# A change to a kernel

A Trainium2 kernel in Tile. Each change is traced through the code before it is run; then its result is given, and at the end why.

## The inputs

From the reference program:

~~~python
D_MODEL = 1024
BATCH = 1
SEQ = 1024
DEPTH = 1
EPS = 1e-6
CHUNK = 64
GLA_HEADS = 4
GLA_DK = 128
GLA_DV = 256
GLA_QK = GLA_HEADS * GLA_DK
GLA_V = GLA_HEADS * GLA_DV
GLA_GATE_RANK = 16
GLA_GATE_TEMP = 16.0
RET_HEADS = 4
RET_DK = 256
RET_DV = 512
RET_QK = RET_HEADS * RET_DK
RET_V = RET_HEADS * RET_DV
ROPE_BASE = 10000.0
IN_SPLITS = (GLA_QK, GLA_QK, GLA_V, GLA_V, GLA_GATE_RANK, RET_QK, RET_QK, RET_V, RET_V, D_MODEL, D_MODEL)
D_IN = sum(IN_SPLITS)
N_GROUPS = 4
EXPERTS_PER_GROUP = 8
N_EXPERTS = N_GROUPS * EXPERTS_PER_GROUP
TOP_K_IN_GROUP = 2
EXPERT_HIDDEN = 512
EXPERT_BLOCK = 128
kernel_name = "hybrid_gla_retnet_hmoe_block"
_drawn_inputs = setup_inputs
def setup_inputs(seed: int = 0) -> dict:
    key = jax.random.key(seed)
    ks = jax.random.split(key, 24)
    f32 = jnp.float32
    def nrm(k, shape, scale):
        return jax.random.normal(k, shape, f32) * scale
    x = jax.random.normal(ks[0], (BATCH, SEQ, D_MODEL), f32)
    offsets = jax.random.randint(ks[1], (BATCH, 1), 0, 512)
    positions = (jnp.arange(SEQ, dtype=jnp.int32)[None, :] + offsets).astype(jnp.int32)
    return {
        "x": x,
        "positions": positions,
        "norm_mix_w": 1.0 + nrm(ks[2], (DEPTH, D_MODEL), 0.02),
        "w_in": nrm(ks[3], (DEPTH, D_MODEL, D_IN), D_MODEL ** -0.5),
        "gla_gk_up": nrm(ks[4], (DEPTH, GLA_GATE_RANK, GLA_QK), GLA_GATE_RANK ** -0.5),
        "gla_gk_bias": nrm(ks[5], (DEPTH, GLA_QK), 0.1),
        "gla_norm_w": 1.0 + nrm(ks[6], (DEPTH, GLA_DV), 0.02),
        "w_branch_gla": nrm(ks[7], (DEPTH, GLA_V, D_MODEL), GLA_V ** -0.5),
        "ret_norm_w": 1.0 + nrm(ks[8], (DEPTH, RET_V), 0.02),
        "w_branch_ret": nrm(ks[9], (DEPTH, RET_V, D_MODEL), RET_V ** -0.5),
        "w_out": nrm(ks[10], (DEPTH, D_MODEL, D_MODEL), D_MODEL ** -0.5),
        "norm_ffn_w": 1.0 + nrm(ks[11], (DEPTH, D_MODEL), 0.02),
        "router_group_w": nrm(ks[12], (DEPTH, D_MODEL, N_GROUPS), D_MODEL ** -0.5),
        "router_group_b": nrm(ks[13], (DEPTH, N_GROUPS), 0.01),
        "router_expert_w": nrm(ks[14], (DEPTH, N_GROUPS, D_MODEL, EXPERTS_PER_GROUP), D_MODEL ** -0.5),
        "router_expert_b": nrm(ks[15], (DEPTH, N_GROUPS, EXPERTS_PER_GROUP), 0.01),
        "expert_w_gate": nrm(ks[16], (DEPTH, N_EXPERTS, D_MODEL, EXPERT_HIDDEN), D_MODEL ** -0.5),
        "expert_w_up": nrm(ks[17], (DEPTH, N_EXPERTS, D_MODEL, EXPERT_HIDDEN), D_MODEL ** -0.5),
        "expert_w_down": nrm(ks[18], (DEPTH, N_EXPERTS, EXPERT_HIDDEN, D_MODEL), EXPERT_HIDDEN ** -0.5),
        "norm_final_w": 1.0 + nrm(ks[19], (D_MODEL,), 0.02),
    }
def setup_inputs(seed=0):
    import zlib
    import numpy as np
    out = dict(_drawn_inputs(seed))
    spreads = {}
    factors = {'gla_norm_w': 11.023,
     'ret_norm_w': 13.012,
     'router_group_b': 20.84,
     'router_expert_b': 15.628,
     'norm_final_w': 8.027,
     'norm_ffn_w': 3.246}
    for name, (base, spread) in spreads.items():
        noise = np.random.default_rng([zlib.crc32(name.encode()), seed]).standard_normal(out[name].shape)
        drawn = base * np.exp(spread * noise) if base else spread * noise
        out[name] = __import__('jax').numpy.asarray(drawn.astype(out[name].dtype))
    for name, factor in factors.items():
        out[name] = (out[name] * factor).astype(out[name].dtype)
    return out
~~~

## The kernel

This version passes the check below. Parts that the changes do not touch are left out, as marked.

~~~python
import numpy as np
import concourse.bass as bass
import concourse.tile as tile
from concourse import mybir
from concourse.bass import ds
import concourse._compat as _compat
def _warn_once_fixed(msg, *args, **kwargs):
    kwargs.pop("level", None)
_compat.warn_once_per_call_stack = _warn_once_fixed
_compat.log.warn_once_per_call_stack = _warn_once_fixed
bass.log.warn_once_per_call_stack = _warn_once_fixed
F32 = mybir.dt.float32
F32R = mybir.dt.float32r
BF16 = mybir.dt.bfloat16
I32 = mybir.dt.int32
AF = mybir.ActivationFunctionType
OP = mybir.AluOpType
AX = mybir.AxisListType
EPS = 1e-6
D = 1024
SEQ = 1024
HALF = 512
NEXP = 32
OFF_GQ, OFF_GK, OFF_GV, OFF_GG, OFF_GD = 0, 512, 1024, 2048, 3072
OFF_RQ, OFF_RK, OFF_RV, OFF_RG = 3088, 4112, 5136, 7184
OFF_MA, OFF_MB = 9232, 10256
GUARD = -60.0
BIG = 3.0e38
NSLOT = 36
NRAW = 5
CAP = 112
_COLS = {}
_W = 0
# ... lines 34 to 37 left out
CONST_W = _W
def _const_table():
    t = np.zeros((128, CONST_W), np.float32)
    def put(name, a):
        o, w = _COLS[name]
        t[:, o:o + w] = np.asarray(a, np.float64).reshape(128, w).astype(np.float32)
# ... lines 44 to 61 left out
TWO_PI = (6.283203125, -1.7818063497543335e-05, 2.430840251310684e-10)
PI = float(np.float32(np.pi))
STEPS = []
def STEP(tc, name):
    STEPS.append((tc.nc.next_id(), name))
def hybrid_block(tc, a, out, dbg=None):
    nc = tc.nc
    ACT, DVE, PE, POOL, SP = nc.scalar, nc.vector, nc.tensor, nc.gpsimd, nc.sync
# ... lines 70 to 88 left out
    consts = top.enter_context(tc.tile_pool(name="consts", bufs=1))
    psum = top.enter_context(tc.tile_pool(name="psum", bufs=8, space=bass.MemoryType.PSUM))
    wraw = top.enter_context(tc.tile_pool(name="wraw", bufs=2))
    wsp = top.enter_context(tc.tile_pool(name="wsp", bufs=2))
    small = top.enter_context(tc.tile_pool(name="small", bufs=2))
    def bank(shape=(128, 512), dt=F32):
        return psum.tile(list(shape), dt, name="bank", tag="bank")
    def rsqrt(dst, src, n, p=128):
        t = small.tile([128, 16], I32, name="rs_i", tag="rs_i")[:p, :n]
        y = small.tile([128, 16], F32, name="rs_y", tag="rs_y")[:p, :n]
        b = small.tile([128, 16], F32, name="rs_b", tag="rs_b")[:p, :n]
        DVE.tensor_scalar(t, src.bitcast(I32), 1, None, op0=OP.logical_shift_right)
        DVE.tensor_scalar(y.bitcast(I32), t, -1, 0x5f3759df, op0=OP.mult, op1=OP.add)
        for i in range(3):
            DVE.tensor_mul(b, y, y)
            DVE.scalar_tensor_tensor(b, b, -0.5, src, op0=OP.mult, op1=OP.mult)
            DVE.scalar_tensor_tensor(dst if i == 2 else y, b, 1.5, y, op0=OP.add, op1=OP.mult)
    def split(hi, lo, src, scale=None):
        if scale is None:
            ACT.copy(hi, src)
            DVE.tensor_sub(lo, src, hi.bitcast(F32))
        else:
            ACT.activation(hi, src, AF.Copy, scale=scale)
            DVE.scalar_tensor_tensor(lo, src, scale, hi.bitcast(F32), op0=OP.mult, op1=OP.subtract)
    class Acc:
        def __init__(self, ps, n):
            self.ps, self.n, self.i = ps, n, 0
        def add(self, lh, ll, rh, rl):
            for l, r in ((lh, rh), (lh, rl), (ll, rh)):
                PE.matmul(self.ps, l, r, start=self.i == 0, stop=self.i == 3 * self.n - 1)
                self.i += 1
    def load_w(src, kt, n, swap=False):
        raw = wraw.tile([128, kt, n], F32, name="w_raw", tag="w_raw")
        SP.dma_start(raw, src)
        if swap:
            hi = wsp.tile([128, kt, 2, n // 2], F32R, name="w_hi", tag="w_hi")
            lo = wsp.tile([128, kt, 2, n // 2], F32R, name="w_lo", tag="w_lo")
# ... lines 126 to 129 left out
        else:
            hi = wsp.tile([128, kt, n], F32R, name="w_hi", tag="w_hi")
            lo = wsp.tile([128, kt, n], F32R, name="w_lo", tag="w_lo")
# ... lines 133 to 136 left out
    ypool = top.enter_context(tc.tile_pool(name="ypool", bufs=8))
    rsm = top.enter_context(tc.tile_pool(name="rsm", bufs=1))
    upool = top.enter_context(tc.tile_pool(name="upool", bufs=4))
    mixers = contextlib.ExitStack()
    trig = mixers.enter_context(tc.tile_pool(name="trig", bufs=1))
    slots = mixers.enter_context(tc.tile_pool(name="slots", bufs=NSLOT))
    def slot(shape=(128, 512), dt=F32):
        return slots.tile(list(shape), dt, name="slot", tag="slot")
# ... lines 145 to 147 left out
    ct = consts.tile([128, CONST_W], F32, name="ct")
    SP.dma_start(ct, a["consts"])
    def C(name):
        o, w = _COLS[name]
        return ct[:, o:o + w]
# ... lines 153 to 158 left out
    def column(eng, name, src, n):
        t = consts.tile([128, n], F32, name=name)
        eng.dma_start(t, src.rearrange("(n p) -> p n", p=128))
        return t
    nmix = column(SP, "nmix", a["norm_mix_w"][0], 8)
    gkb = column(POOL, "gkb", a["gla_gk_bias"][0], 4)
    gku = consts.tile([16, 512], F32, name="gku")
# ... lines 166 to 169 left out
    wr = consts.tile([128, 8, 36], F32, name="wr")
# ... lines 171 to 173 left out
    rb = consts.tile([128, 36], F32, name="rb")
# ... lines 175 to 178 left out
    strict_b = consts.tile([128, 128], BF16, name="strict_b")
    DVE.tensor_copy(strict_b, C("strict"))
    ones_b = consts.tile([128, 128], BF16, name="ones_b")
    DVE.memset(ones_b, 1.0)
    s_gla = consts.tile([128, 4, 256], F32, name="s_gla")
    E_all = consts.tile([128, 2, 8, 32], F32, name="E_all")
    rk_all = consts.tile([128, 8, 2], F32, name="rk_all")
    rows_v = consts.tile([128, 8, 2, 2], F32, name="rows_v")
    DVE.tensor_copy(rows_v[:, :, :, 0], desth)
    DVE.tensor_copy(rows_v[:, :, :, 1], destl)
    wts_v = consts.tile([128, 8, 2, 3], BF16, name="wts_v")
    rows_b = consts.tile([128, 8, 2, 2, 32], BF16, name="rows_b")
    wts_b = consts.tile([128, 8, 2, 3, 32], BF16, name="wts_b")
    avs = consts.tile([128, 8, 2, CAP], BF16, name="avs")
    base = consts.tile([128, 32], F32, name="base")
    DVE.memset(base, 0.0)
    flag_i = consts.tile([1, 2], I32, name="flag_i")
# ... lines 196 to 198 left out
    def sq_sum(dst, src, cols):
        j = small.tile([128, 512], BF16, name="junk", tag="junk")[:src.shape[0], :cols]
        ACT.activation(j, src, AF.Square, accum_out=dst)
    def rms_tail(rstd, s2, n, p=128):
        ss = small.tile([128, 16], F32, name="ss")
        DVE.tensor_add(ss[:p, :n], s2[:p, :n, 0], s2[:p, :n, 1])
        DVE.tensor_scalar(ss[:p, :n], ss[:p, :n], 1.0 / D, EPS, op0=OP.mult, op1=OP.add)
        rsqrt(rstd[:p, :n], ss[:p, :n], n, p)
    class Half:
        def __init__(self, half):
            self.half, self.tok0 = half, HALF * half
            self.kept = {}
            self.x = x_t[:, 4 * half:4 * half + 4, :]
        def load_x(self):
            if self.half == 0:
                self.xn = x0
                return
            self.xn = [[slot(), slot()] for t in range(4)]
            for t in range(4):
                for c in range(2):
                    SP.dma_start(self.xn[t][c], self.x[:, t, 512 * c:512 * c + 512])
        def norm_x(self, t):
            s2 = small.tile([128, 4, 2], F32, name="s2")
            rstd = small.tile([128, 16], F32, name="rstd")
            for c in range(2):
                sq_sum(s2[:, 0, c:c + 1], self.xn[t][c], 512)
            rms_tail(rstd, s2, 1)
            for c in range(2):
                DVE.tensor_scalar(self.xn[t][c], self.xn[t][c], rstd[:, 0:1], None, op0=OP.mult)
        def turn_tile(self, ps, k, t):
            PE.transpose(ps[:, 128 * t:128 * t + 128], self.xn[t][k // 4][:, 128 * (k % 4):128 * (k % 4) + 128], ident)
        def turn_out(self, ps, k):
            if k % 4 == 0:
                self.ut = [upool.tile([128, 4, HALF], F32R, name=n, tag="big") for n in ("uh", "ul")]
            hi, lo = (z[:, k % 4, :] for z in self.ut)
            split(hi, lo, ps, nmix[:, k:k + 1])
            self.uh.append(hi)
            self.ul.append(lo)
        def start_x(self):
            self.uh, self.ul = [], []
            banks = [bank() for k in range(8)]
            for t in range(4):
                self.norm_x(t)
                for k in range(8):
                    self.turn_tile(banks[k], k, t)
            for k in range(8):
                self.turn_out(banks[k], k)
        def turn_x(self):
            self.uh, self.ul = [], []
            for k in range(8):
                ps = bank()
                for t in range(4):
                    self.turn_tile(ps, k, t)
                self.turn_out(ps, k)
        def feat(self, w, c0):
            ps = bank()
            acc = Acc(ps, 8)
            for k in range(8):
                acc.add(w[0][:, k, c0:c0 + 128], w[1][:, k, c0:c0 + 128], self.uh[k], self.ul[k])
            return ps
        def toks(self, w, part, accs):
            if part == 0:
                accs[:] = [Acc(bank(), 8) for t in range(4)]
            for t in range(4):
                for k in range(4):
                    s = slice(128 * t, 128 * t + 128)
                    accs[t].add(self.uh[4 * part + k][:, s], self.ul[4 * part + k][:, s], w[0][:, k, :], w[1][:, k, :])
        def gate(self, w, i, c, keep=False):
            for j in range(2):
                ps = self.feat(w, 128 * j)
                s = slot()
                ACT.activation(s, ps, AF.Sigmoid)
                if keep:
                    self.kept[2 * c + j] = s
                else:
                    SP.dma_start(sm_d[i][:, 2 * c + j, :], s)
        def decay_in(self, w):
            ps = self.feat(w, 0)
            self.gd = slot((16, 512))
            ACT.copy(self.gd, ps[0:16, :])
        def decay_a(self):
            self.la, self.es = [], []
            for h in range(4):
                ps = bank()
                PE.matmul(ps, gku[:, 128 * h:128 * h + 128], self.gd, start=True, stop=True)
                l, e = slot(), slot()
                DVE.tensor_scalar(l, ps, gkb[:, h:h + 1], 0.0, op0=OP.add, op1=OP.min)
                ACT.activation(e, ps, AF.Abs, bias=gkb[:, h:h + 1])
                self.la.append(l)
                self.es.append(e)
            for h in range(4):
                ACT.activation(self.es[h], self.es[h], AF.Exp, scale=-1.0)
        def decay_b(self):
            self.mn = small.tile([128, 4], F32, name="mn")
            for h in range(4):
                e, l = self.es[h], self.la[h]
                ACT.activation(e, e, AF.Ln, bias=1.0)
                DVE.tensor_sub(l, l, e)
                SP.dma_start(la_d[:, h, :], l)
                DVE.tensor_tensor_scan(e, C("reset"), l, 0.0, op0=OP.mult, op1=OP.add)
                DVE.tensor_reduce(self.mn[:, h:h + 1], e.rearrange("p (c i) -> p c i", c=4)[:, :, 127], axis=AX.X, op=OP.min)
        def decay_c(self):
            self.ep, self.en = [], []
            self.el = small.tile([128, 4, 4], F32, name="el")
# ... lines 303 to 310 left out
            mn1 = small.tile([128, 1], F32, name="mn1")
            DVE.tensor_reduce(mn1, self.mn, axis=AX.X, op=OP.min)
            self.mn1 = mn1
        def decay_d(self):
            ps = bank()
            PE.transpose(ps[0:1, 0:128], self.mn1, ident)
            mn2 = small.tile([1, 2], F32, name="mn2")
            DVE.tensor_reduce(mn2[:, 0:1], ps[0:1, 0:128], axis=AX.X, op=OP.min)
            DVE.tensor_scalar(mn2[:, 1:2], mn2[:, 0:1], 16.0 * GUARD, None, op0=OP.is_lt)
            DVE.tensor_copy(flag_i[:, self.half:self.half + 1], mn2[:, 1:2])
        def gla_q(self, w, pair):
            self.qt = []
            for j in range(2):
                ps = self.feat(w, 128 * j)
                q = self.ep[2 * pair + j]
                DVE.scalar_tensor_tensor(q, ps, 128.0 ** -0.5, q, op0=OP.mult, op1=OP.mult)
                self.qt.append(q)
        def gla_k(self, w, pair):
            self.kt = []
            for j in range(2):
                ps = self.feat(w, 128 * j)
                k = self.en[2 * pair + j]
                DVE.tensor_mul(k, ps, k)
                self.kt.append(k)
        def gla_v(self, w, part):
            if part == 0:
                self.accs = []
            self.toks(w, part, self.accs)
            if part == 1:
                self.v = []
                for t in range(4):
                    s = slot((128, 2, 256))
                    ACT.copy(s.rearrange("p j d -> p (j d)"), self.accs[t].ps)
                    self.v.append(s)
        def gla_g(self, w, part, pair):
            if part == 0:
                self.accs = []
            self.toks(w, part, self.accs)
            if part == 1:
                self.gg = getattr(self, "gg", {})
                for t in range(4):
                    s = slot((128, 2, 256))
                    ACT.activation(s.rearrange("p j d -> p (j d)"), self.accs[t].ps, AF.Silu)
                    self.gg[pair, t] = s
        def gla_scores(self):
            self.sc, self.kk = [], []
            for j in range(2):
                q, k = self.qt[j], self.kt[j]
                ps = bank((128, 4, 128))
                for c in range(4):
                    PE.matmul(ps[:, c, :], k[:, 128 * c:128 * c + 128], q[:, 128 * c:128 * c + 128], start=True, stop=True)
                sc = slot((128, 4, 128))
                DVE.tensor_mul(sc, ps, mask[:, None, :].broadcast_to([128, 4, 128]))
# ... lines 364 to 370 left out
        def gla_chunk(self, c, pair):
            half = self.half
            first = half == 0 and c == 0
            last = half == 1 and c == 3
            self.og = getattr(self, "og", {})
            po = bank((128, 2, 256))
            so = slot((128, 2, 256))
            self.og[pair, c] = so
            for j in range(2):
                h = 2 * pair + j
                vc = self.v[c][:, j, :]
                PE.matmul(po[:, j, :], self.sc[j][:, c, :], vc, start=True, stop=first)
                if not first:
                    PE.matmul(po[:, j, :], self.qt[j][:, 128 * c:128 * c + 128], s_gla[:, h, :], start=False, stop=True)
                if not last:
                    pu = bank((128, 256))
                    PE.matmul(pu, self.kk[j][:, c, :], vc, start=True, stop=True)
                    el = self.el[:, h, c:c + 1]
                    if first:
                        DVE.tensor_scalar(s_gla[:, h, :], pu, el, None, op0=OP.mult)
                    else:
                        tmp = small.tile([128, 256], F32, name="s_tmp", tag="s_tmp")
                        DVE.tensor_add(tmp, pu, s_gla[:, h, :])
                        DVE.tensor_scalar(s_gla[:, h, :], tmp, el, None, op0=OP.mult)
            ACT.copy(so, po)
        def gla_exact(self):
            half = self.half
            flag = nc.values_load(flag_i[0:1, half:half + 1], min_val=0, max_val=1)
            with tc.If(flag > 0):
                ones = small.tile([128, 1], F32, name="ones_f")
                DVE.memset(ones, 1.0)
                def room(dt=F32):
                    return ypool.tile([128, HALF], dt, name="yb", tag="yb")
                def feats(c0):
                    ps = bank()
                    for k in range(8):
                        w, u = room(), room()
                        SP.dma_start(w[:, :128], w_in[:, k, c0:c0 + 128])
                        DVE.tensor_add(u, self.uh[k].bitcast(F32), self.ul[k].bitcast(F32))
                        PE.matmul(ps, w[:, :128], u, start=k == 0, stop=k == 7)
                    return ps
                for h in range(4):
                    q, k, al = room(), room(), room()
# ... lines 414 to 422 left out
                    with tc.For_i(0, 256, n) as i:
                        s0 = small.tile([128, n], F32, name="s0")
# ... lines 425 to 428 left out
                        s1 = small.tile([128, n], F32, name="s1")
                        ps = bank((128, 4, n))
                        for u in range(n):
                            vb, kv = room(), room()
                            SP.dma_start(vb, vt_d[ds(i + (256 * h + u), 1), :].broadcast_to([128, HALF]))
                            DVE.tensor_mul(kv, k, vb)
                            DVE.tensor_tensor_scan(vb, al, kv, s0[:, u:u + 1], op0=OP.mult, op1=OP.add)
                            DVE.tensor_copy(s1[:, u:u + 1], vb[:, HALF - 1:HALF])
                            DVE.tensor_mul(kv, vb, q)
                            for t in range(4):
                                PE.matmul(ps[:, t, u:u + 1], kv[:, 128 * t:128 * t + 128], ones, start=True, stop=True)
                        ob = small.tile([128, 4, n], F32, name="ob")
                        ACT.copy(ob, ps)
# ... lines 442 to 448 left out
        def gla_norm(self, pair):
            ss = small.tile([128, 16], F32, name="ss")[:, :8]
            rstd = small.tile([128, 16], F32, name="rstd")[:, :8]
            for t in range(4):
                for j in range(2):
                    sq_sum(ss[:, 2 * t + j:2 * t + j + 1], self.og[pair, t][:, j, :], 256)
            DVE.tensor_scalar(ss, ss, 1.0 / 256, EPS, op0=OP.mult, op1=OP.add)
            rsqrt(rstd, ss, 8)
            for t in range(4):
                for j in range(2):
                    o = self.og[pair, t][:, j, :]
                    DVE.scalar_tensor_tensor(o, o, rstd[:, 2 * t + j:2 * t + j + 1], self.gg[pair, t][:, j, :],
                                             op0=OP.mult, op1=OP.mult)
        def gla_turn(self, pair):
            if pair == 0:
                self.gh, self.gl = [], []
            for j in range(2):
                for f in range(2):
                    ps = bank()
                    for t in range(4):
                        PE.transpose(ps[:, 128 * t:128 * t + 128], self.og[pair, t][:, j, 128 * f:128 * f + 128], ident)
                    hi, lo = slot(dt=F32R), slot(dt=F32R)
                    split(hi, lo, ps, gnw[:, f:f + 1])
                    self.gh.append(hi)
                    self.gl.append(lo)
        def gla_y(self, w, c):
            for j in range(2):
                s = slot()
                SP.dma_start(s, sm_d[0][:, 2 * c + j, :])
                ps = bank()
                acc = Acc(ps, 8)
                for k in range(8):
                    acc.add(w[0][:, k, 128 * j:128 * j + 128], w[1][:, k, 128 * j:128 * j + 128], self.gh[k], self.gl[k])
                DVE.tensor_mul(s, s, ps)
                SP.dma_start(ma_d[:, 2 * c + j, :], s)
        def angles(self):
# ... lines 485 to 488 left out
            DVE.tensor_copy(n_, pos_i)
            DVE.tensor_scalar(ang, n_, C("theta"), None, op0=OP.mult)
            MG = 1.5 * 2.0 ** 23
            DVE.tensor_scalar(n_, ang, 1.0 / (2.0 * np.pi), MG, op0=OP.mult, op1=OP.add)
            DVE.tensor_scalar(n_, n_, MG, None, op0=OP.subtract)
            DVE.tensor_scalar(nh, n_, MG * 2048, None, op0=OP.add)
            DVE.tensor_scalar(nh, nh, MG * 2048, None, op0=OP.subtract)
            DVE.tensor_sub(nl, n_, nh)
            for i, c in enumerate(TWO_PI[:2]):
                DVE.scalar_tensor_tensor(r, nh, -c, ang if i == 0 else r, op0=OP.mult, op1=OP.add)
                DVE.scalar_tensor_tensor(r, nl, -c, r, op0=OP.mult, op1=OP.add)
            DVE.scalar_tensor_tensor(r, n_, -TWO_PI[2], r, op0=OP.mult, op1=OP.add)
            self.sin = trig.tile([128, HALF], F32, name="sin_t")
            self.cos = trig.tile([128, HALF], F32, name="cos_t")
            def wrap(z, tmp):
                DVE.tensor_scalar(tmp, z, PI, -2.0 * np.pi, op0=OP.is_gt, op1=OP.mult)
                DVE.tensor_add(z, z, tmp)
            wrap(r, ang)
            DVE.tensor_scalar(ang, r, -PI, 2.0 * np.pi, op0=OP.is_lt, op1=OP.mult)
            DVE.tensor_add(r, r, ang)
            DVE.tensor_scalar(r, r, PI, -PI, op0=OP.min, op1=OP.max)
# ... lines 510 to 514 left out
        def rotary(self, w):
            pe, po = self.feat(w, 0), self.feat(w, 128)
            res = []
            for p0, p1, op in ((pe, po, OP.subtract), (po, pe, OP.add)):
                t0, t1 = slot(), slot()
                DVE.tensor_mul(t0, p0, self.cos)
                DVE.tensor_mul(t1, p1, self.sin)
                DVE.tensor_tensor(t0, t0, t1, op=op)
                hi, lo = slot(dt=F32R), slot(dt=F32R)
                split(hi, lo, t0)
                res.append((t0, hi, lo))
            return res
        def ret_k(self, w):
            self.kr = self.rotary(w)
        def ret_q(self, w):
            self.qr = self.rotary(w)
        def ret_kturn(self):
            self.kh, self.kl = [], []
            for j2 in range(2):
                ps = bank((128, 2, 256))
                for j in range(2):
                    for two in range(2):
                        c0 = 128 * (2 * j2 + j)
                        PE.transpose(ps[:, j, 128 * two:128 * two + 128], self.kr[two][0][:, c0:c0 + 128], ident)
                hi, lo = slot((128, 2, 256), F32R), slot((128, 2, 256), F32R)
                split(hi, lo, ps)
                self.kh += [hi[:, 0], hi[:, 1]]
                self.kl += [lo[:, 0], lo[:, 1]]
        def ret_scores(self):
            self.ph, self.pl = [], []
            for j in range(4):
# ... lines 546 to 548 left out
                acc = Acc(ps[:, :512 - i0], 2)
                s = slice(128 * j, 128 * j + 128)
                for two in range(2):
                    _, khi, klo = self.kr[two]
# ... lines 553 to 556 left out
                dg = small.tile([128, 128], F32, name="diag", tag="diag")
# ... lines 558 to 563 left out
        def ret_v(self, w, part, h):
            if part == 0:
                self.accs = []
            self.toks(w, part, self.accs)
            if part == 1:
                self.vh = [slot(dt=F32R) for _ in range(4)]
                self.vl = [slot(dt=F32R) for _ in range(4)]
                for t in range(4):
                    split(self.vh[t], self.vl[t], self.accs[t].ps, gneg[:, h, t:t + 1])
        def ret_g(self, w, part, h):
            if part == 0:
                self.accs = []
            self.toks(w, part, self.accs)
            if part == 1:
                self.sg = [slot() for _ in range(4)]
                for t in range(4):
                    ACT.activation(self.sg[t], self.accs[t].ps, AF.Silu)
        def ret_state(self, h):
            gam = 1.0 - 2.0 ** (-5.0 - h)
            if self.half == 0:
                for two in range(2):
                    ps = bank()
                    acc = Acc(ps, 4)
                    for j in range(4):
                        s = slice(128 * two, 128 * two + 128)
                        acc.add(self.kh[j][:, s], self.kl[j][:, s], self.vh[j], self.vl[j])
                    st = slot()
# ... lines 591 to 601 left out
        def ret_hand(self):
            o = {k: getattr(self, k) for k in ("qr", "ph", "pl", "vh", "vl", "sg")}
            if self.half:
                o["sh"], o["sl"] = self.sh, self.sl
            self.o = o
        def ret_out(self, h):
            o = self.o
            mv = small.tile([128, 4, 2], F32, name="mv")
            for i in range(4):
                ps = bank()
                acc = Acc(ps, i + 1 + (2 if self.half else 0))
                if self.half:
                    for two in range(2):
                        _, qhi, qlo = o["qr"][two]
                        s = slice(128 * i, 128 * i + 128)
                        acc.add(qhi[:, s], qlo[:, s], o["sh"][two], o["sl"][two])
                for j in range(i + 1):
                    s = slice(128 * (i - j), 128 * (i - j) + 128)
                    acc.add(o["ph"][j][:, s], o["pl"][j][:, s], o["vh"][j], o["vl"][j])
                bs = small.tile([128, 6], F32, name="bs", tag="bs")
                DVE.bn_stats(bs, ps)
                DVE.bn_aggr(mv[:, i, :], bs)
                DVE.scalar_tensor_tensor(o["sg"][i], ps, mv[:, i, 0:1], o["sg"][i], op0=OP.subtract, op1=OP.mult)
            rstd = small.tile([128, 16], F32, name="rstd")
            vv = small.tile([128, 16], F32, name="ss")
# ... lines 627 to 632 left out
        def ret_turn(self, h):
            sg = self.o["sg"]
            self.oh, self.ol = [], []
            for f in range(4):
                ps = bank()
                for t in range(4):
                    PE.transpose(ps[:, 128 * t:128 * t + 128], sg[t][:, 128 * f:128 * f + 128], ident)
                hi, lo = slot(dt=F32R), slot(dt=F32R)
                split(hi, lo, ps, rnw[:, 4 * h + f:4 * h + f + 1])
                self.oh.append(hi)
                self.ol.append(lo)
        def ret_y(self, w, h, c):
            if h == 0 and c == 0:
                self.yb = [ypool.tile([128, HALF], F32, name="yb", tag="yb") for f in range(8)]
            for f in range(4):
                ps = bank()
                acc = Acc(ps, 4)
                for k in range(4):
                    s = slice(128 * f, 128 * f + 128)
                    acc.add(w[0][:, k, s], w[1][:, k, s], self.oh[k], self.ol[k])
                y = self.yb[4 * c + f]
# ... lines 654 to 665 left out
        def load_m(self):
            self.mg, self.mh, self.ml = [], [], []
            for f in range(8):
                m = slot()
                SP.dma_start(m, ma_d[:, f, :])
                g = self.kept.get(f)
                if g is None:
                    g = slot()
                    SP.dma_start(g, sm_d[1][:, f, :])
                self.mg.append((m, g))
        def load_h(self):
            self.ht = [[slot(), slot()] for t in range(4)]
            self.s2 = rsm.tile([128, 4, 2], F32, name="s2r")
            self.nfb = [slot(), slot()]
            src = a["norm_ffn_w"]
            for c in range(2):
                for t in range(4):
                    SP.dma_start(self.ht[t][c], self.x[:, t, 512 * c:512 * c + 512])
                SP.dma_start(self.nfb[c], bass.AP(tensor=src.tensor, offset=src.offset + 512 * c, ap=[[0, 128], [1, 512]]))
        def project(self, w, c, part):
            if part == 0:
                self.accs_h = [Acc(bank(), 8) for t in range(4)]
            for t in range(4):
                s = slice(128 * t, 128 * t + 128)
                for k in range(4):
                    self.accs_h[t].add(self.mh[4 * part + k][:, s], self.ml[4 * part + k][:, s], w[0][:, k, :], w[1][:, k, :])
                if part == 1:
                    h = self.ht[t][c]
                    DVE.tensor_add(h, h, self.accs_h[t].ps)
                    SP.dma_start(h_d[self.tok0 + 128 * t:self.tok0 + 128 * t + 128, 512 * c:512 * c + 512], h)
                    sq_sum(self.s2[:, t, c:c + 1], h, 512)
        def turn_h(self, c):
# ... lines 698 to 711 left out
            if c == 0:
                self.lg = rsm.tile([128, 4, 36], F32, name="lg")
# ... lines 714 to 716 left out
        def route_a(self):
            self.rstd = rstd = rsm.tile([128, 4], F32, name="rstd_r")
            rms_tail(rstd, self.s2, 4)
            for c in range(2):
                for t in range(4):
                    s = self.ht[t][c]
                    ACT.activation(s, s, AF.Copy, scale=rstd[:, t:t + 1])
                    r0 = self.tok0 + 128 * t
                    SP.dma_start(u2_d[r0:r0 + 128, 512 * c:512 * c + 512], s)
        def route_b(self):
# ... lines 727 to 730 left out
            def sm_(n, name):
                return rsm.tile([128, 4, n], F32, name=name)
            def col(t):
                return t[:, :, 0]
            def first_max(src, n, name):
                mx, km = sm_(1, name + "mx"), sm_(1, name + "km")
                e, oh = sm_(n, name + "e"), sm_(n, name + "oh")
                DVE.tensor_reduce(col(mx), src, axis=AX.X, op=OP.max)
                DVE.tensor_tensor(e, src, mx.broadcast_to([128, 4, n]), op=OP.is_equal)
                DVE.tensor_mul(e, e, C("desc")[:, None, 0:n].broadcast_to([128, 4, n]))
                DVE.tensor_reduce(col(km), e, axis=AX.X, op=OP.max)
                DVE.tensor_tensor(oh, e, km.broadcast_to([128, 4, n]), op=OP.is_equal)
                return mx, oh
            def chosen(kk, oh):
                E = E_all[:, kk, 4 * half:4 * half + 4, :]
                DVE.tensor_mul(E.rearrange("p t (g e) -> p t g e", g=4),
                               ohg[:, :, :, None].broadcast_to([128, 4, 4, 8]),
                               oh[:, :, None, :].broadcast_to([128, 4, 4, 8]))
                for i in range(2):
                    POOL.tensor_mul(rows_b[:, 4 * half:4 * half + 4, kk, i, :], E,
                                    rows_v[:, 4 * half:4 * half + 4, kk, i:i + 1].broadcast_to([128, 4, 32]))
                return E
            mg, ohg = first_max(lg[:, :, 0:4], 4, "g")
            tmp = rsm.tile([128, 4, 4, 8], F32, name="etmp")
# ... lines 755 to 759 left out
            E0 = chosen(0, oh1)
            DVE.scalar_tensor_tensor(es, oh1, -BIG, es, op0=OP.mult, op1=OP.add)
            m2, oh2 = first_max(es, 8, "b")
            E1 = chosen(1, oh2)
            self.eb = rsm.tile([128, 4, 32], BF16, name="eb")
            DVE.tensor_add(self.eb, E0, E1)
            self.r = mg, m1, m2
        def route_c(self):
            half = self.half
            ps = bank((128, 5, 32))
            for t in range(4):
                for i in range(t):
                    PE.matmul(ps[:, t, :], ones_b, self.eb[:, i, :], start=i == 0, stop=False)
                PE.matmul(ps[:, t, :], strict_b, self.eb[:, t, :], start=t == 0, stop=True)
            for i in range(4):
                PE.matmul(ps[:, 4, :], ones_b, self.eb[:, i, :], start=i == 0, stop=i == 3)
            rk = rsm.tile([128, 4, 32], F32, name="rk")
            DVE.tensor_add(rk, ps[:, 0:4, :], base[:, None, :].broadcast_to([128, 4, 32]))
            for kk in range(2):
                tm = rsm.tile([128, 4, 32], F32, name="rkt")
# ... lines 780 to 782 left out
        def route_d(self):
            half, lg = self.half, self.lg
            mg, m1, m2 = self.r
            def sm_(n, name):
                return rsm.tile([128, 4, n], F32, name=name)
            ge, gs, gi = sm_(4, "ge"), sm_(1, "gs"), sm_(1, "gi")
            dd, den, wt = sm_(1, "dd"), sm_(1, "den"), sm_(2, "wt")
            DVE.tensor_tensor(ge, lg[:, :, 0:4], mg.broadcast_to([128, 4, 4]), op=OP.subtract)
            ACT.activation(ge, ge, AF.Exp)
# ... lines 792 to 796 left out
            DVE.reciprocal(den, den)
            DVE.tensor_mul(wt[:, :, 0:1], gi, den)
            DVE.tensor_mul(wt[:, :, 1:2], wt[:, :, 0:1], dd)
            pt = wts_v[:, 4 * half:4 * half + 4]
            for i in range(3):
                DVE.tensor_copy(pt[:, :, :, i], wt)
                if i < 2:
                    DVE.tensor_sub(wt, wt, pt[:, :, :, i])
            for kk in range(2):
                for i in range(3):
                    DVE.tensor_mul(wts_b[:, 4 * half:4 * half + 4, kk, i, :], E_all[:, kk, 4 * half:4 * half + 4, :],
                                   pt[:, :, kk, i:i + 1].broadcast_to([128, 4, 32]))
    def list_rows(ps, half):
        for kk in range(2):
            DVE.tensor_tensor(avs[:, 4 * half:4 * half + 4, kk, :], C("iota")[:, None, 0:CAP].broadcast_to([128, 4, CAP]),
                              rk_all[:, 4 * half:4 * half + 4, kk:kk + 1].broadcast_to([128, 4, CAP]), op=OP.is_equal)
        for kk in range(2):
            for t in range(4 * half, 4 * half + 4):
                PE.matmul(ps, avs[:, t, kk, :], rows_b[:, t, kk], start=t == 0 and kk == 0, stop=t == 7 and kk == 1)
    def list_wts(ps, half):
        for kk in range(2):
            for t in range(4 * half, 4 * half + 4):
                PE.matmul(ps, avs[:, t, kk, :], wts_b[:, t, kk], start=t == 0 and kk == 0, stop=t == 7 and kk == 1)
    def rows_out(ps, gix):
        d0 = rsm.tile([CAP, 32], F32, name="d0")
        DVE.tensor_scalar(d0, ps[:, 0, :], 32.0, 4096.0, op0=OP.mult, op1=OP.add)
        DVE.tensor_add(gix, ps[:, 1, :], d0)
    def wts_out(ps, swt):
        d0 = rsm.tile([CAP, 32], F32, name="d0")
        DVE.tensor_copy(d0, ps[:, 2, :])
        DVE.tensor_add(d0, ps[:, 1, :], d0)
        DVE.tensor_add(swt, ps[:, 0, :], d0)
    gix = consts.tile([CAP, 32], I32, name="gix")
    swt = consts.tile([CAP, 32], F32, name="swt")
    class Lists:
        half = 2
        def first(self):
            self.pr, self.pw = bank((CAP, 2, 32)), bank((CAP, 3, 32))
            list_rows(self.pr, 0)
            list_wts(self.pw, 0)
        def rows(self):
            list_rows(self.pr, 1)
            rows_out(self.pr, gix)
        def wts(self):
            list_wts(self.pw, 1)
            wts_out(self.pw, swt)
    lists = Lists()
    H = [Half(0), Half(1)]
    prog = []
    def add(fn, *args, spec=None):
        prog.append((spec, fn, args))
    def s256(off, swap=False):
        return (w_in[:, :, off:off + 256], 8, 256, swap)
    def s512(w, off, part):
        return (w[:, 4 * part:4 * part + 4, off:off + 512], 4, 512, False)
    def seq(z):
        d = {}
        def put(name, fn, *args, spec=None):
            d.setdefault(name, []).append((spec, fn, args))
# ... lines 856 to 883 left out
        for h in range(4):
            put(f"rk{h}", z.ret_k, spec=s256(OFF_RK + 256 * h, True))
            put(f"rq{h}", z.ret_q, spec=s256(OFF_RQ + 256 * h, True))
            for part in range(2):
                put(f"rv{h}{part}", z.ret_v, part, h, spec=s512(w_in, OFF_RV + 512 * h, part))
# ... lines 889 to 899 left out
        for c in range(2):
            for part in range(2):
                put(f"wo{c}{part}", z.project, c, part, spec=s512(w_out, 512 * c, part))
            put(f"th{c}", z.turn_h, c)
        return d
    S = [seq(z) for z in H]
    S.append({n: [(None, getattr(lists, n), ())] for n in ("first", "rows", "wts")})
    def do(half, *names):
        for n in names:
            prog.extend(S[half][n])
    def middle(half, mix):
        def at(n):
            for z, names in mix.get(n, ()):
                do(z, *names)
# ... lines 914 to 978 left out
    mp = moe.enter_context(tc.tile_pool(name="mp", bufs=2))
    mk = moe.enter_context(tc.tile_pool(name="mk", bufs=1))
    mraw = moe.enter_context(tc.tile_pool(name="mraw", bufs=NRAW))
    count = [0]
    def raw_tile(shape):
        i = count[0] % (6 + NRAW)
        count[0] += 1
        if i < 4:
            return upool.tile(shape, F32, name="m_raw", tag="big")
        if i < 6:
            return wraw.tile(shape, F32, name="m_raw", tag="w_raw")
        return mraw.tile(shape, F32, name="m_raw", tag="m_raw")
    def dsplit(raw):
        shape = list(raw.shape)
        hi = wsp.tile(shape, F32R, name="m_hi", tag="w_hi")
        lo = wsp.tile(shape, F32R, name="m_lo", tag="w_lo")
        n = shape[1] // 2
        for s in (slice(0, n), slice(n, 2 * n)):
            split(hi[:, s], lo[:, s], raw[:, s])
        return hi, lo
    class Expert:
        def __init__(self, wg, wu, wd, xg, gi, wt):
            self.wg, self.wu, self.wd, self.xg, self.gi, self.wt = wg, wu, wd, xg, gi, wt
        def rows(self):
            POOL.indirect_dma_start(out=self.xg, out_offset=None, in_=u2_d[:, :],
                                    in_offset=bass.IndirectOffsetOnAxis(ap=self.gi, axis=0),
                                    bounds_check=SEQ - 1, oob_is_err=False)
            self.xh = mp.tile([128, 8, CAP], F32R, name="xh")
            self.xl = mp.tile([128, 8, CAP], F32R, name="xl")
            xs = self.xg.rearrange("t (f k) -> t k f", k=8)
            for g in range(2):
                ps = bank((128, 4, CAP))
                for k in range(4):
                    PE.transpose(ps[:, k, :], xs[:, 4 * g + k, :], ident[0:CAP, 0:CAP])
                split(self.xh[:, 4 * g:4 * g + 4], self.xl[:, 4 * g:4 * g + 4], ps)
        def gate_up(self):
            self.accs = [Acc(bank((CAP, 512)), 8), Acc(bank((CAP, 512)), 8)]
            for g in range(2):
                for w, acc in zip((self.wg, self.wu), self.accs):
                    raw = raw_tile([128, 4, 512])
                    SP.dma_start(raw, w.rearrange("(p k) n -> p k n", k=8)[:, 4 * g:4 * g + 4, :])
                    hi, lo = dsplit(raw)
                    for k in range(4):
                        acc.add(self.xh[:, 4 * g + k, :], self.xl[:, 4 * g + k, :], hi[:, k, :], lo[:, k, :])
            self.hid = ypool.tile([CAP, 512], F32, name="hid", tag="yb")
            ACT.activation(self.hid, self.accs[0].ps, AF.Silu)
            DVE.tensor_mul(self.hid, self.hid, self.accs[1].ps)
        def turn(self):
            ps = bank((128, 4, CAP))
            hs = self.hid.rearrange("t (f k) -> t k f", k=4)
            for k in range(4):
                PE.transpose(ps[:, k, :], hs[:, k, :], ident[0:CAP, 0:CAP])
            self.hh = ypool.tile([128, 4, CAP], F32R, name="hh", tag="yb")
            self.hl = ypool.tile([128, 4, CAP], F32R, name="hl", tag="yb")
            split(self.hh, self.hl, ps)
        def down(self, last=False):
            accs = [Acc(bank((CAP, 512)), 4), Acc(bank((CAP, 512)), 4)]
            for g in range(2):
                raw = raw_tile([128, 2, 1024])
                SP.dma_start(raw, self.wd.rearrange("(p k) n -> p k n", k=4)[:, 2 * g:2 * g + 2, :])
                hi, lo = dsplit(raw)
                for n in range(2):
                    for k in range(2):
                        s = slice(512 * n, 512 * n + 512)
                        accs[n].add(self.hh[:, 2 * g + k, :], self.hl[:, 2 * g + k, :], hi[:, k, s], lo[:, k, s])
            if last:
                return accs
            ys = mp.tile([CAP, D], F32, name="ys")
            for n in range(2):
                ACT.activation(ys[:, 512 * n:512 * n + 512], accs[n].ps, AF.Copy, scale=self.wt)
            POOL.indirect_dma_start(out=h_d[:, :], out_offset=bass.IndirectOffsetOnAxis(ap=self.gi, axis=0), in_=ys,
                                    in_offset=None, bounds_check=SEQ - 1, oob_is_err=False, compute_op=OP.add)
    count = [0]
    STEP(tc, "lists")
    xgs = []
    for i in range(3):
        t = mk.tile([CAP, D], F32, name=f"xg{i}")
        POOL.memset(t, 0.0)
        xgs.append(t)
    ex = [Expert(a["expert_w_gate"][0, e], a["expert_w_up"][0, e], a["expert_w_down"][0, e], xgs[e % 3],
                 gix[:, e:e + 1], swt[:, e:e + 1]) for e in range(NEXP)]
    def overflow():
        cf = mp.tile([1, 32], F32, name="cf")
        ci = mk.tile([1, 32], I32, name="ci")
        nb_f = mp.tile([1, 1], F32, name="nb_f")
        nb_i = mk.tile([1, 1], I32, name="nb_i")
        DVE.tensor_reduce(nb_f, base[0:1, :], axis=AX.X, op=OP.max)
        DVE.tensor_scalar(cf, C("iota")[0:1, 1:33], float(CAP), nb_f, op0=OP.mult, op1=OP.is_lt)
        DVE.tensor_reduce(nb_f, cf, axis=AX.X, op=OP.add)
        DVE.tensor_copy(nb_i, nb_f)
        nb = nc.values_load(nb_i[0:1, 0:1], min_val=0, max_val=(SEQ - 1) // CAP)
        with tc.If(nb > 0):
            gix2 = mp.tile([CAP, 32], I32, name="gix2")
            swt2 = mp.tile([CAP, 32], F32, name="swt2")
            with tc.For_i(0, nb, 1):
                DVE.tensor_scalar(rk_all, rk_all, -float(CAP), None, op0=OP.add)
                DVE.tensor_scalar(base, base, -float(CAP), None, op0=OP.add)
                DVE.tensor_scalar(cf, base[0:1, :], 0.0, None, op0=OP.max)
                DVE.tensor_copy(ci, cf)
                pr, pw = bank((CAP, 2, 32)), bank((CAP, 3, 32))
                for half in range(2):
                    list_rows(pr, half)
                    list_wts(pw, half)
                rows_out(pr, gix2)
                wts_out(pw, swt2)
                SP.dma_start(ix_d, gix2)
                SP.dma_start(iw_d, swt2)
                with tc.For_i(0, NEXP, 1) as e:
                    left = nc.values_load(ci[0:1, ds(e, 1)], min_val=0, max_val=SEQ)
                    with tc.If(left > 0):
                        gi = mp.tile([CAP, 1], I32, name="gi")
                        wi = mp.tile([CAP, 1], F32, name="wi")
                        SP.dma_start(gi, ix_d[:, ds(e, 1)])
                        SP.dma_start(wi, iw_d[:, ds(e, 1)])
                        x = Expert(a["expert_w_gate"][0, ds(e, 1)].rearrange("o k n -> (o k) n"),
                                   a["expert_w_up"][0, ds(e, 1)].rearrange("o k n -> (o k) n"),
                                   a["expert_w_down"][0, ds(e, 1)].rearrange("o k n -> (o k) n"), xgs[0], gi, wi)
                        x.rows()
                        x.gate_up()
                        x.turn()
                        x.down()
    ex[0].rows()
    for e in range(NEXP):
        STEP(tc, f"expert{e}")
        ex[e].gate_up()
        if e + 1 < NEXP:
            ex[e + 1].rows()
        if 0 < e < NEXP - 1:
            ex[e - 1].down()
        ex[e].turn()
        if e == NEXP - 2:
            ex[e].down()
        if e == 3:
            overflow()
    STEP(tc, "final")
    fw = raw_tile([128, D])
    src = a["norm_final_w"]
    SP.dma_start(fw, bass.AP(tensor=src.tensor, offset=src.offset, ap=[[0, 128], [1, D]]))
    def final_norm(zs, p):
        n = len(zs)
        s2 = small.tile([128, 4, 2], F32, name="s2")
        rstd = small.tile([128, 16], F32, name="rstd")
        for i, z in enumerate(zs):
            for c in range(2):
                sq_sum(s2[:p, i, c:c + 1], z[:, 512 * c:512 * c + 512], 512)
        rms_tail(rstd, s2, n, p)
        for i, z in enumerate(zs):
            DVE.scalar_tensor_tensor(z, z, rstd[:p, i:i + 1], fw[:p], op0=OP.mult, op1=OP.mult)
    hr = ex[-2].xg
    POOL.indirect_dma_start(out=hr, out_offset=None, in_=h_d[:, :],
                            in_offset=bass.IndirectOffsetOnAxis(ap=ex[-1].gi, axis=0),
                            bounds_check=SEQ - 1, oob_is_err=False)
    accs = ex[-1].down(last=True)
    zs = []
    for t in range(0, 8, 2):
        zz = raw_tile([128, 2, D])
        for i in range(2):
            SP.dma_start(zz[:, i, :], h_d[128 * (t + i):128 * (t + i) + 128, :])
            zs.append(zz[:, i, :])
    for t in range(0, 8, 2):
        if t == 4:
            for n in range(2):
                s = slice(512 * n, 512 * n + 512)
                DVE.scalar_tensor_tensor(hr[:, s], accs[n].ps, ex[-1].wt, hr[:, s], op0=OP.mult, op1=OP.add)
            final_norm([hr], CAP)
        final_norm(zs[t:t + 2], 128)
        for i in range(2):
            SP.dma_start(out_t[:, t + i, :], zs[t + i])
    POOL.indirect_dma_start(out=out[0], out_offset=bass.IndirectOffsetOnAxis(ap=ex[-1].gi, axis=0), in_=hr,
                            in_offset=None, bounds_check=SEQ - 1, oob_is_err=False)
    moe.close()
    top.close()
_INS = ["x", "positions", "norm_mix_w", "w_in", "gla_gk_up", "gla_gk_bias", "gla_norm_w", "w_branch_gla", "ret_norm_w",
        "w_branch_ret", "w_out", "norm_ffn_w", "router_group_w", "router_group_b", "router_expert_w", "router_expert_b",
        "expert_w_gate", "expert_w_up", "expert_w_down", "norm_final_w"]
def kernel(**inputs):
    import concourse.bacc as bacc
    from concourse.bass_utils import run_bass_kernel_spmd
    nc = bacc.Bacc("TRN2", target_bir_lowering=False, num_devices=1)
    arrays, a = {}, {}
    for name in _INS + ["consts"]:
        v = _const_table() if name == "consts" else np.ascontiguousarray(inputs[name])
        arrays[f"in_{name}_dram"] = v
        a[name] = nc.dram_tensor(f"in_{name}_dram", v.shape, mybir.dt.from_np(v.dtype), kind="ExternalInput").ap()
    out = nc.dram_tensor("out_0_dram", (1, SEQ, D), F32, kind="ExternalOutput").ap()
    with tile.TileContext(nc) as tc:
        hybrid_block(tc, a, out)
    r = run_bass_kernel_spmd(nc, [arrays], core_ids=[0])
    return r.results[0]["out_0_dram"]
~~~

## The check

Each version is built for the chip and then run in the instruction-level simulator with its race detector on. The run must end, and the outputs must be finite and agree with the reference within bounds. A version can fail by a data race, a semaphore race, a deadlock, NaN or inf, wrong values, a read of memory that it has not written, or a refusal by the build. The simulator fills memory that was never written with NaN and refuses most reads of bytes that still belong to an earlier tile. Tile gives a tile its slot at its first write; tiles of one tag take their slots in the order in which the code first writes them, while other ready work may be reordered; a deadlock over slots is found when the kernel is built.

## Change 1, to the kernel above

~~~diff
--- before.py
+++ after.py
@@ -1108,8 +1108,8 @@
         ex[e].turn()
         if e == NEXP - 2:
             ex[e].down()
-        if e == 3:
-            overflow()
+    accs = ex[-1].down(last=True)
+    overflow()
     STEP(tc, "final")
     fw = raw_tile([128, D])
     src = a["norm_final_w"]
@@ -1128,7 +1128,6 @@
     POOL.indirect_dma_start(out=hr, out_offset=None, in_=h_d[:, :],
                             in_offset=bass.IndirectOffsetOnAxis(ap=ex[-1].gi, axis=0),
                             bounds_check=SEQ - 1, oob_is_err=False)
-    accs = ex[-1].down(last=True)
     zs = []
     for t in range(0, 8, 2):
         zz = raw_tile([128, 2, D])
~~~

### Trace

1. The diff, in order.
- Hunk 1 removes `if e == 3: overflow()` from the expert loop. It adds `accs = ex[-1].down(last=True)` and then `overflow()` after the loop. This touches PSUM tag "bank" (`bufs=8`), the raw_tile rotation (tags "big", "w_raw", "m_raw"), wsp "w_hi"/"w_lo", ypool "yb", mp "xh"/"xl"/"ys", `xgs[0]`, `h_d`, `rk_all` and `base`.
- Hunk 2 removes the old `down(last=True)` from after the `hr` gather. `fw` and the `zz` tiles now follow `down` and `overflow` in the rotation.

2. What lives across the `If`? `down(last=True)` allocates `accs = [Acc(bank((CAP, 512)), 4), Acc(bank((CAP, 512)), 4)]` and returns before evacuation. The reader is `DVE.scalar_tensor_tensor(hr[:, s], accs[n].ps, ...)` at `t == 4`, after `overflow()`. Two of the 8 banks therefore stay held through the whole `with tc.If(nb > 0)` block. Each is a separate tile padded to a bank, so no `start=True` matmul inside the block shares a bank with them, provided the slots are really held.

3. What lived across it before? At e = 3 the order is ex[3].gate_up, ex[4].rows, ex[2].down, ex[3].turn, overflow. All their banks are evacuated by `split`, Silu/`tensor_mul` or the `ys` copy, so no bank was held. SBUF tiles did cross: ex[4].xh and xl (1 of 2 slots in each tag) and ex[3].hh and hl (2 of 8 "yb"). Tiles of a shared tag can thus cross the block while it allocates from that tag. After the move these SBUF tiles are already consumed, since ex[31].down reads hh/hl before the block, so SBUF pressure falls.

4. Do 6 banks suffice inside? Peak demand, by program order:
- `pr, pw`: 2 banks, read by `rows_out` and `wts_out` before the inner `For_i`.
- `x.rows()`: 2 banks, each freed by `split`.
- `x.gate_up()`: 2 banks, open together.
- `x.turn()`: 1 bank.
- `x.down()`: 2 banks.

The total is 9 allocations, already more than 8 in the passing version, so slots are reused inside the block. The inner loop has 7, and at most 2 must be open at once. Even with pr/pw held to the end of their scope, 2 + 2 + 2 = 6 ≤ 8. Slots come from the free pool at first write, and each release depends only on earlier work. No wait cycle follows from the printed lines.

5. The raw rotation, period 6 + NRAW = 11. `count = [0]` is reset before the experts. Each expert takes 4 (gate_up) + 2 (down). The allocation sequence:
- Loop: 32·4 + 31·2 = 190.
- ex[31].down: 190, 191 (mod 11: 3, 4).
- overflow: 192 to 197 (5, 6, 7, 8, 9, 10).
- `fw`: 198 (0, "big").
- `zz`: 199 to 202 (1, 2, 3 "big"; 4 "w_raw").

Tag "big" has `bufs=4` and holds fw plus three zz, exactly 4. The earlier "big" tiles, 187 to 190, are consumed by `dsplit`. Before the change fw was 196 (9, "m_raw") and zz was the same 199 to 202. The fourth "big" slot is now needed and it exists. fw is [128, 1024] fp32, 4 KiB, under the 8 KiB of the tag, so no space grows.

6. `xgs[0]` and `hr`. `hr = ex[-2].xg` = xgs[30 % 3] = xgs[0], the tile the overflow expert gathers into. The order is now ex[30].rows, the overflow rows (if taken), then the `hr` gather. These are tracked accesses on one tile. Rows skipped by `bounds_check` keep finite values from `POOL.memset(t, 0.0)` or earlier gathers, and the final scatter skips them with the same `gi`.

7. `h_d` ordering. The overflow's accumulate scatter follows ex[30].down and precedes the `hr` gather and the `zz` loads, so overflow contributions reach the final norm. The Trainium skill, "DMA: Bandwidth & Descriptors", says a shared queue does not order such DMAs. The order rests on Tile's dependency tracking on `h_d` and on the `If` being scheduled as one unit. The declaration of `h_d` is left out.

8. State. `overflow` alters `rk_all` and `base` and writes gix2/swt2. It leaves `gix` and `swt` untouched, and `ex[-1].gi` and `ex[-1].wt` point to those. Nothing after it reads `rk_all`. The tag "d0" in rsm is free by then. No new instruction or operand appears, and the final DVE op still has one PSUM input.

9. Weighing. The riskiest new access is the late read of `accs[n].ps` across a conditional block with loops that draw from "bank". It is closed by `bufs=8` against a peak of 6, and by SBUF tiles crossing the same block in the passing version. The second risk, "big" filled exactly, is closed by `upool ... bufs=4`. A slot deadlock at build remains the residual possibility, but the printed lines do not force one. The version is expected to pass.

Verdict before the run: it passes the check (chance of passing: 72 in 100).

### Result

The version deadlocked.

~~~text
DeadlockException: Deadlock detected!
Tile bank_19488 (needed by I-19469, BassTileConditionalBlock from kernel.py::1070) is waiting for a slot of tag 'bank' (without tag= or offset=, a tile's tag is its name) of pool 'psum' (bufs=8); only 2 of that tag's slots are held (by bank_19405, bank_19406), but this control-flow block can't start until as many are free as its body uses.
If the tiles on a line above must be live at the same time, raise bufs= for their tag or give some of them another tag.
  line 1163, in kernel: with tile.TileContext(nc) as tc:
~~~

## Trying a fix

The message says that the block from line 1070, `with tc.If(nb > 0)`, waits until as many "bank" slots are free as its body uses, while `bank_19405` and `bank_19406` hold 2 of 8. They are the two accumulators of `accs = ex[-1].down(last=True)`, which the change put before `overflow()`; their reader at `t == 4` comes after it. The body makes 2 + 2 + 2 + 1 + 2 = 9 bank allocations, and the block can't start until as many slots are free as its body uses, so a peak of 6 open banks does not settle it: more than the 6 free ones are asked for. The repair must empty both banks before the block and keep the moved order. Copying them to a "ys" tile does so: `mp` has two slots of that tag and the body takes one.

~~~diff
--- before.py
+++ after.py
@@ -1110,4 +1110,7 @@
             ex[e].down()
     accs = ex[-1].down(last=True)
+    yl = mp.tile([CAP, D], F32, name="ys")
+    for n in range(2):
+        ACT.copy(yl[:, 512 * n:512 * n + 512], accs[n].ps)
     overflow()
     STEP(tc, "final")
@@ -1139,5 +1142,5 @@
             for n in range(2):
                 s = slice(512 * n, 512 * n + 512)
-                DVE.scalar_tensor_tensor(hr[:, s], accs[n].ps, ex[-1].wt, hr[:, s], op0=OP.mult, op1=OP.add)
+                DVE.scalar_tensor_tensor(hr[:, s], yl[:, s], ex[-1].wt, hr[:, s], op0=OP.mult, op1=OP.add)
             final_norm([hr], CAP)
         final_norm(zs[t:t + 2], 128)
~~~

Both banks lose their last reader before the block, so all 8 can be free. The new crossing tile holds 1 of 2 "ys" slots against one allocation in the body, the same count as "xh" had in the passing version. The tag and its size exist already, so no space grows. The block's raw tiles take one "w_raw" and five "m_raw", none held. The fp32 copy keeps the values. A hidden demand in another tag is the remaining risk. Chance of passing: 88 in 100.

The patched version passed the check.

The patched version passed, not run on a chip, so freeing both banks before the block cures the fault. The run gives no figure for the body's demand. "The repair must empty both banks before the block" is too strong: a body that used at most 6 banks would also fit, and so would the last `down` issued after `overflow()`, at the cost of that part of the change. The patch costs two ACT copies and one "ys" slot held across the block.

## Why change 1 failed

The rule that decides comes from the message: a control-flow block starts only when as many slots of a tag are free as its body uses. Before the change, at `e == 3`, every bank allocated earlier had its reader ahead of `overflow()`, so none was held when the block began. After it, the readers of two banks waited behind the block while the block waited for those banks.

On a chip. The build stops while the instructions are being ordered, so no program exists and nothing reaches a chip.

The trace in hindsight. Step 4 went wrong. Step 2 had found the two held banks, but step 4 closed the suspicion with "2 + 2 + 2 = 6 ≤ 8" and "Slots come from the free pool at first write". It assumed that peak liveness alone decides whether a conditional body gets its slots, as in straight-line code. Its own total of 9 allocations against 6 free slots was the number to weigh. That the passing version fitted 9 allocations into 8 banks showed reuse of slots, and not that the block could start with fewer free.

Step 3's precedent was not counted. `xh` had 1 of 2 held with 1 allocated inside, and "yb" had 2 of 8 held with 3 allocated inside. In both, the body's whole count fitted beside the held tiles, so neither supported "bank", where no tile had crossed. The patched version's "ys" tile, 1 of 2 held with 1 allocated inside, follows that precedent and passed. Step 9 leaned on the precedent without this count, and it was wrong to call the risk closed by "`bufs=8` against a peak of 6". The rotation numbers in step 5 recount correctly.

To carry over. When a change leaves a pool tile that the body does not use live across a control-flow block, such as a `tc.If`, whose body allocates from the same tag, compare `bufs` minus the held tiles with the number of tiles of that tag the body allocates, capped at `bufs`, not with the number live at once. If the body's count is no larger, the block fits. If it is larger and the held tiles are read only after the block, as here, treat a deadlock at build as likely: the message does not say how the slots that a body uses are counted, so the number of allocations is only the safe bound.
